# A change to a kernel

A Trainium2 kernel in raw Bass. Each change is traced through the code before it is run; then its result is given, and at the end why.

## The inputs

From the reference program:

~~~python
D_MODEL = 1024
BATCH = 1
SEQ = 512
DEPTH = 2
DEC_BATCH = 8
DEC_SEQ = 16
PAST_LEN = 256
CHUNK = 64
Q_BLOCK = 128
N_A = DEPTH // 2
N_B = DEPTH - N_A
SB_HEADS = 16
SB_HEAD_DIM = D_MODEL // SB_HEADS
SB_WIDTH = SB_HEADS * SB_HEAD_DIM
DA_HEADS = 8
DA_HEAD_DIM = D_MODEL // (2 * DA_HEADS)
DA_V_DIM = 2 * DA_HEAD_DIM
DA_WIDTH = DA_HEADS * DA_V_DIM
DA_QK_WIDTH = DA_HEADS * 2 * DA_HEAD_DIM
ROT_DIM = DA_HEAD_DIM // 4
ROPE_THETA = 500000.0
NORM_EPS = 1e-6
MASK_VALUE = -1e30
kernel_name = "yoco_stickbreak_diffattn_stream_step"
_drawn_inputs = setup_inputs
def setup_inputs(seed: int = 0) -> dict:
    key = jax.random.key(seed)
    ks = jax.random.split(key, 32)
    f32 = jnp.float32
    D = D_MODEL
    sd = D ** -0.5
    def nrm(k, shape, s=1.0):
        return jax.random.normal(k, shape, f32) * s
    def gain(k, shape):
        return 1.0 + 0.05 * jax.random.normal(k, shape, f32)
    return {
        "x_prompt": nrm(ks[0], (BATCH, SEQ, D)),
        "x_sample": nrm(ks[1], (DEC_BATCH, DEC_SEQ, D)),
        "c_prompt": nrm(ks[2], (BATCH, D)),
        "c_sample": nrm(ks[3], (DEC_BATCH, D)),
        "cache_a_k": nrm(ks[4], (N_A, DEC_BATCH, PAST_LEN, SB_HEADS, SB_HEAD_DIM)),
        "cache_a_v": nrm(ks[5], (N_A, DEC_BATCH, PAST_LEN, SB_HEADS, SB_HEAD_DIM)),
        "cache_b_k": nrm(ks[6], (DEC_BATCH, PAST_LEN, DA_HEADS, 2, DA_HEAD_DIM)),
        "cache_b_v": nrm(ks[7], (DEC_BATCH, PAST_LEN, DA_HEADS, DA_V_DIM)),
        "ln_pre_a": gain(ks[8], (N_A, D)),
        "ln_post_a": gain(ks[9], (N_A, D)),
        "mod_w_a": nrm(ks[10], (N_A, D, 3 * D), sd),
        "mod_b_a": nrm(ks[11], (N_A, 3 * D), 0.02),
        "w_in_a": nrm(ks[12], (N_A, D, 4 * SB_WIDTH), sd),
        "w_out_a": nrm(ks[13], (N_A, SB_WIDTH, D), SB_WIDTH ** -0.5),
        "ln_kv": gain(ks[14], (D,)),
        "mod_w_kv": nrm(ks[15], (D, 2 * D), sd),
        "mod_b_kv": nrm(ks[16], (2 * D,), 0.02),
        "w_kv_b": nrm(ks[17], (D, DA_QK_WIDTH + DA_WIDTH), sd),
        "ln_pre_b": gain(ks[18], (N_B, D)),
        "ln_post_b": gain(ks[19], (N_B, D)),
        "mod_w_b": nrm(ks[20], (N_B, D, 3 * D), sd),
        "mod_b_b": nrm(ks[21], (N_B, 3 * D), 0.02),
        "w_in_b": nrm(ks[22], (N_B, D, DA_QK_WIDTH + DA_WIDTH), sd),
        "w_out_b": nrm(ks[23], (N_B, DA_WIDTH, D), DA_WIDTH ** -0.5),
        "lambda_q1": nrm(ks[24], (N_B, DA_HEAD_DIM), 0.1),
        "lambda_k1": nrm(ks[25], (N_B, DA_HEAD_DIM), 0.1),
        "lambda_q2": nrm(ks[26], (N_B, DA_HEAD_DIM), 0.1),
        "lambda_k2": nrm(ks[27], (N_B, DA_HEAD_DIM), 0.1),
        "subln_b": gain(ks[28], (N_B, DA_V_DIM)),
    }
def setup_inputs(seed=0):
    import zlib
    import numpy as np
    out = dict(_drawn_inputs(seed))
    spreads = {}
    factors = {'mod_b_kv': 2.701, 'lambda_q1': 5.746, 'lambda_k1': 8.0}
    for name, (base, spread) in spreads.items():
        noise = np.random.default_rng([zlib.crc32(name.encode()), seed]).standard_normal(out[name].shape)
        drawn = base * np.exp(spread * noise) if base else spread * noise
        out[name] = __import__('jax').numpy.asarray(drawn.astype(out[name].dtype))
    for name, factor in factors.items():
        out[name] = (out[name] * factor).astype(out[name].dtype)
    return out
~~~

## The kernel

This version passes the check below. Parts that the changes do not touch are left out, as marked.

~~~python
import math
from contextlib import ExitStack
import numpy as np
import concourse.bass as bass
from concourse import mybir
from concourse.alu_op_type import AluOpType as ALU
F32 = mybir.dt.float32
BF16 = mybir.dt.bfloat16
F32R = mybir.dt.float32r
ACT = mybir.ActivationFunctionType
AX = mybir.AxisListType
P = 128
D = 1024
KT = D // P
SEQ = 512
NT = SEQ // P
NSEQ = 8
NEW = 16
TT = NT + 1
TOK = TT * P
PAST = 256
PK = PAST // P
KEYS = PAST + NEW
PAIRS = 8
HD = 64
NC = 512
ROWS = 1 + NSEQ
# ... lines 28 to 33 left out
HEAD = 8
# ... lines 35 to 65 left out
def build(nc, i, o):
    ctx = ExitStack()
    with ctx:
        def sb(name, shape, dt=F32):
            return ctx.enter_context(nc.sbuf_tensor(name, shape, dt))
        def sem(name):
            return ctx.enter_context(nc.semaphore(name))
        arena = sb("arena", [P, 141 * KB])
# ... lines 74 to 78 left out
        X, RA, RB, RC, RD, KN = (region(20) for _ in range(6))
        WR, RH = region(16), region(5)
# ... lines 81 to 86 left out
        def cut(r, a, /, **dims):
            names = " ".join(dims)
            return sub(r, a, math.prod(dims.values())).rearrange(f"p ({names}) -> p {names}", **dims)
# ... lines 90 to 98 left out
        ident = const[:, C_ID:C_ID + P]
# ... lines 100 to 114 left out
        first = [cut(r, 0, k=KT, n=NC) for r in (RA, RB, RC, RD)]
        cT, cin = cut(RH, 0, k=KT, r=32), cut(RH, 1, k=KT, r=ROWS)
        lamv = cut(RH, 1.5, a=4, d=HD)
        gvec = [[sub(X, 8 * l + 4 * b, D) for b in range(2)] for l in range(2)]
        def msum(m):
            return sub(RH, 3, NC) if m % 2 == 0 else sub(RC, 16, NC) if m < 4 else sub(X, 16, NC)
        xh, h32a = tok(KN), feat(RB)
        kT, qT, gT, v, knat, qnat = feat(RA), feat(RB), feat(RC), tok(RD), tok(KN), tok(RC)
        xh2, hkv32, hb32 = tok(RC), feat(RD), feat(RB)
        kbT, qbT, vb, kbn, qbn, obuf = feat(RA), feat(RB), tok(RD), tok(KN), tok(X), tok(X)
        ysb = tok(KN)
        junk = [sub(RH, 2 * b, NC) for b in range(2)]
        qz = cut(WR, 8, b=2, h=2, n=NC)
        AT = cut(KN, 0, h=2, j=NT, q=NC)
        vst = cut(KN, 16, b=2, j=NT, n=P)
        beta, stay, ex = cut(X, 0, b=4, n=NC), cut(X, 8, b=4, n=NC), cut(X, 16, b=2, n=NC)
        pr, wT = cut(KN, 0, b=2, c=2, n=NC), cut(KN, 8, b=2, n=NC)
        kc = [cut(RD, 8 * b, k=PK, n=D) for b in range(2)]
        vc = [cut(KN, 8 * b, k=PK, n=D) for b in range(2)]
# ... lines 134 to 139 stand in the diff
        vcb = [kbT[:, 4 * b:4 * b + 4, 0:SEQ].rearrange("p (k c) n -> p k c n", c=2) for b in range(2)]
        vnewb = [qbT[:, 2 * b:2 * b + 2, 0:SEQ] for b in range(2)]
        ktcb = [cut(KN, 8.5 * b, k=PAIRS, n=KEYS) for b in range(2)]
        qbb = cut(KN, 17, k=PAIRS, n=32)
        WTW = P + NEW
        swT = cut(KN, 18, k=3, n=WTW)
        gate0 = G[0][:, :, :].rearrange("p a n -> p (a n)")
        spr, cmat, osb = cut(gate0, 0, g=2, n=KEYS), cut(gate0, 3, g=2, n=P), cut(gate0, 4, b=2, n=2 * P)
        osq = qbT[:, 4:6, 0:SEQ]
        ps = [ctx.enter_context(nc.psum_tensor(f"bank{b}", [P, NC], F32)) for b in range(8)]
# ... lines 150 to 176 left out
        chunks = [("ak", wa, 2), ("ak", wa, 3), ("av", wa, 4), ("av", wa, 5), ("aq", wa, 0), ("aq", wa, 1),
# ... lines 178 to 180 left out
        SL = 4
        A0, YA, B0, YB = 0, 6, 8, 14
# ... lines 183 to 204 left out
        s_const, s_mask, s_x, s_c, s_vec = sem("const_in"), sem("mask_in"), sem("x_in"), sem("c_in"), sem("vectors_in")
        s_maskb, s_silu_c, s_cz, s_lam, s_lamx, s_sub = (sem(n) for n in (
            "masks_cast", "silu_c", "c_zeroed", "lambda_dots", "lambda_exp", "subln_scaled"))
        s_gb, s_first = sem("gate_vectors_in"), [sem(f"first_in{n}") for n in range(4)]
        s_w, s_mw = [sem(f"weights_in{b}") for b in range(2)], [sem(f"mod_weights_in{b}") for b in range(2)]
        s_whi, s_wlo, s_wu = sem("w_high"), sem("w_low"), sem("w_slot_used")
        s_mu, s_macc, s_msum, s_mout, s_mdone = (sem(n) for n in (
            "mod_slot_used", "mod_first_summed", "mod_partial_read", "mod_out", "mod_read"))
        s_dve = sem("dve_chain")
        s_ss, s_var, s_sqrt, s_rstd, s_xh, s_xhA = (sem(n) for n in (
            "squares_summed", "variance", "sqrt_done", "rstd_ready", "normed_dve", "normed_act"))
        NORM_DVE, NORM_ACT = (4, 0, 2), (1, 3)
        s_tr, s_trA, s_trV = sem("transposed"), sem("transposed_read_act"), sem("transposed_read_dve")
        s_pj, s_pjA, s_pjV = sem("projected"), sem("projected_read_act"), sem("projected_read_dve")
        s_hhi, s_hlo, s_hhs, s_hls = sem("h_high"), sem("h_low"), sem("h_high_samples"), sem("h_low_samples")
        s_stored = {n: sem("stored_" + n) for n in ("ak", "av", "bk", "bv")}
        s_rot = sem("rotated")
        s_yv, s_ysr, s_x2, s_xr, s_xs = (sem(n) for n in (
            "y_variance", "y_sqrt", "x_updated", "x_back", "x_spilled"))
        s_gact, s_gate = sem("gate_silu"), sem("gated")
        s_zero = sem("zeroed")
        s_gw = [[sem(f"g_weights_in{l}{b}") for b in range(2)] for l in "ab"]
# ... lines 227 to 235 stand in the diff
            "wt_ready", "o_ready", "o_read"))
        (d_kt, d_krA, d_krV, d_q, d_s, d_mx, d_nb, d_p, d_rc, d_rs, d_cm, d_wt, d_wtr, d_o, d_or) = (
            sem("d_" + n) for n in ("k_transposed", "k_read_act", "k_read_dve", "q_staged", "s_ready",
                                    "max", "neg_max", "p_ready", "reciprocal", "row_scale", "combiner", "wt_ready",
                                    "wt_read", "o_ready", "o_read"))
        d_k, d_v, d_vn, d_out = ([sem(f"d_{n}{b}") for b in range(2)] for n in ("k_in", "v_in", "vnew_in", "o_out"))
        s_osq, s_oss, s_ov, s_osr, s_og, s_oin, s_out = (sem(n) for n in (
# ... lines 243 to 249 left out
        def wait_read(eng, ci, t):
            for e, v_ in freed[ci, t]:
                eng.wait_ge({"act": s_pjA, "dve": s_pjV}[e], v_)
# ... lines 253 to 322 left out
        def _(sp):
            sp.dma_start(cin, i["cT"]).then_inc(s_c, 16)
            sp.dma_start(const[:, :], i["consts"]).then_inc(s_const, 16)
            sp.dma_start(first[0], i["mod_w_a"][0].rearrange("(k p) n -> p k n", p=P)[:, :, 0:NC]).then_inc(s_first[0], 16)
# ... lines 327 to 336 left out
            def load(n):
                ci, s = divmod(n, SL)
                if n >= 2:
                    sp.wait_ge(s_wlo, n - 1)
                sp.dma_start(wraw[n % 2].rearrange("p (k n) -> p k n", k=2), piece(chunks[ci][1], chunks[ci][2], s))\
                    .then_inc(s_w[n % 2], 16)
# ... lines 343 to 350 left out
            for n in range(SL * YA):
# ... lines 352 to 357 left out
                if 2 <= n + 2 < SL * YA:
                    load(n + 2)
            def gates(l, slots):
                def one(p, b):
                    sp.dma_start(wraw[b].rearrange("p (k n) -> p k n", k=KT), gcols[l][:, :, bass.ts(p, P)]).then_inc(s_gw[l][b], 16)
                sp.wait_ge(s_wlo, slots)
                one(0, 0)
                one(1, 1)
                with sp.Fori(0, PAIRS // 2 - 1) as it:
                    for b in range(2):
                        sp.wait_ge(s_glo[l], it * 2 + (HEAD + b + 1))
                        one(it * 2 + (b + 2), b)
            gates(0, SL * YA)
# ... lines 371 to 377 stand in the diff
            sp.wait_ge(a_vst, HEAD + PAIRS)
            load_k(0, 0)
            load_k(1, 1)
            sp.wait_ge(s_glo[0], HEAD + PAIRS)
            load(SL * YA)
            load(SL * YA + 1)
            sp.wait_ge(a_or, HEAD + PAIRS)
# ... lines 385 to 387 left out
            with sp.Fori(1, NSEQ // 2) as it:
                for b in range(2):
                    s = it * 2 + b
                    sp.wait_ge(c_kt, s * 4 + (HEAD - 4))
                    load_k(s, b)
                    load_v(s, b)
            sp.wait_ge(c_z, HEAD + 2 * NSEQ)
            sp.dma_start(x[:, 0:NT, :], i["x_prompt"].rearrange("b (t p) n -> p (b t) n", p=P)).then_inc(s_xr, 16)
            sp.dma_start(x[:, NT, :], i["x_sample"].rearrange("s q n -> (s q) n")).then_inc(s_xr, 16)
            for n in range(SL * YA + 2, SL * B0 + 2):
                load(n)
# ... lines 399 to 401 left out
            for n in range(SL * B0 + 2, SL * YB):
                load(n)
# ... lines 404 to 406 left out
            sp.wait_ge(b_or, HEAD + NT * PAIRS)
            sp.wait_ge(s_stored["bv"], 32)
            def rows_out(s, b):
                sp.wait_ge(d_or, s + (HEAD + 1))
                for j in range(4):
                    sp.dma_start(o_scratch[s][:, :, j, :],
                                 osb[32 * j:32 * j + NEW, b].rearrange("p (g n) -> p g n", g=2)).then_inc(d_out[b], 16)
            def load_caches(first, b, out, key=True):
                s = first + b
                if key:
                    sp.wait_ge(d_kt, s * 4 + (HEAD - 4))
                    sp.dma_start(kcb[b], caches["bk"][s]).then_inc(d_k[b], 16)
                sp.wait_ge(d_o, s + (HEAD - 1))
                for k in range(PK):
                    sp.dma_start(vcb[b][:, k], caches["bv"][s, :, k].rearrange("p (c n) -> p c n", c=2)).then_inc(d_v[b], 16)
                sp.dma_start(vnewb[b][0:NEW], bv_rows[s].rearrange("q (c n) -> q c n", c=2)).then_inc(d_vn[b], 16)
                if out:
                    rows_out(first + (b - 2), b)
            load_caches(0, 0, False, key=False)
            load_caches(0, 1, False)
            with sp.Fori(1, NSEQ // 2) as it:
                for b in range(2):
                    load_caches(it * 2, b, True)
            sp.wait_ge(d_kt, HEAD + 4 * (NSEQ - 1))
            load(SL * YB)
            load(SL * YB + 1)
            rows_out(NSEQ - 2, 0)
            rows_out(NSEQ - 1, 1)
            for b in range(2):
# ... lines 436 to 444 stand in the diff
                sp.dma_start(out_p["y"][:, t, :] if t < NT else out_s["y"], x[:, t, :]).then_inc(s_out, 16)
            sp.wait_ge(s_out, 16 * TT)
            sp.wait_ge(s_stored["bk"], 32)
        @block.gpsimd
        def _(pool):
            for s in (a_qz, a_vst, c_q, b_qz, d_q):
# ... lines 451 to 460 left out
            def stage_q(p, b, src, done, scores, per):
                pool.wait_ge(scores, p * per + (HEAD - per))
                for h in range(2):
                    rows = slice(HD * h, HD * (h + 1))
                    nc.gpsimd.tensor_copy(qz[rows, b, h, :], src[rows, p, 0:SEQ]).then_inc(done, 1)
                    pool.wait_ge(done, p * 2 + (HEAD + h + 1))
            def stage_new(s, b, kt_src, q_src, kt_dst, q_dst, done, z_done):
                pool.wait_ge(z_done, s * 2 + HEAD)
                new = bass.ds(s * NEW + SEQ, NEW)
                copies = [(kt_dst[b][:, :, PAST:KEYS], kt_src[:, :, new]), (q_dst[0:HD, :, 0:NEW], q_src[0:HD, :, new]),
# ... lines 471 to 482 left out
            with pool.Fori(0, PAIRS // 2) as it:
                for b in range(2):
                    p = it * 2 + b
                    stage_q(p, b, qT, a_qz, a_z, 8)
                    pool.wait_ge(a_av, p + (HEAD - 1))
                    nc.gpsimd.tensor_copy(vst[:, b], v[:, 0:NT, bass.ts(p, P)]).then_inc(a_vst, 1)
                    pool.wait_ge(a_vst, p + (HEAD + 1))
            pool.wait_ge(a_or, HEAD + PAIRS)
            zero(qb)
            with pool.Fori(0, NSEQ // 2) as it:
                for b in range(2):
                    stage_new(it * 2 + b, b, kT, qT, ktc, qb, c_q, c_z)
            pool.wait_ge(c_t, HEAD + 2 * NSEQ)
            for b in range(2):
                zero(qz[HD:P, b, 0, :])
                zero(qz[0:HD, b, 1, :])
# ... lines 499 to 503 left out
            with pool.Fori(0, PAIRS // 2) as it:
                for b in range(2):
                    stage_q(it * 2 + b, b, qbT, b_qz, b_s, NT)
            pool.wait_ge(b_or, HEAD + NT * PAIRS)
            zero(qbb)
            zero(swT[:, :, P:WTW])
            with pool.Fori(0, NSEQ // 2) as it:
                for b in range(2):
# ... lines 512 to 518 stand in the diff
            nc.scalar.activation(cT[:, :, 0:ROWS], cin, ACT.Silu).then_inc(s_silu_c, 1)
            act.wait_ge(s_lam, 1)
            nc.scalar.activation(small[:, 2:4], small[:, 0:2], ACT.Exp).then_inc(s_lamx, 1)
            def square_sums(stage, dst, ready):
                for t in range(TT):
                    ready(t)
                    nc.scalar.activation(dst[:, t, :], x[:, t, :], ACT.Square,
# ... lines 526 to 530 left out
                for t in NORM_ACT:
                    nc.scalar.activation(dst[:, t, :], x[:, t, :], ACT.Copy, scale=rstd[:, TT * stage + t:TT * stage + t + 1])\
                        .then_inc(s_xhA, 1)
            def w_high(n):
                if n >= SL * len(chunks):
# ... lines 536 to 539 left out
                nc.scalar.activation(whl[:, n % 2, 0, :], wraw[n % 2], ACT.Copy).then_inc(s_whi, 1)
            def h_high(name, k):
                split_ready(act, name, k)
                n = h_columns(name)
                nc.scalar.activation(hhi[:, k, n], h_src[name][:, k, n], ACT.Copy).then_inc(s_hhi, 1)
            def read(ci):
                kind, c = chunks[ci][0], chunks[ci][2]
                for t in range(TT):
                    for e, v_ in freed[ci, t]:
# ... lines 549 to 551 left out
                        if kind[0] == "y":
                            act.wait_ge(s_pjA, v_ - 1)
                            nc.scalar.activation(junk[t % 2], ps[t][:, :], ACT.Square,
                                                 accum_out=ysq[:, c, t:t + 1]).then_inc(s_pjA, 1)
                        else:
                            nc.scalar.activation(dst_of[kind][:, t, NC * (c % 2):NC * (c % 2 + 1)], ps[t][:, :],
                                                 ACT.Copy).then_inc(s_pjA, 1)
            def read_group(stage, idx, dst):
                n, grp = tr_of[stage][idx]
                if "act" in uses[n][0]:
                    act.wait_ge(s_tr, n + 1)
                    nc.scalar.activation(tr_dst(dst, grp), tr_bank(n, grp), ACT.Copy).then_inc(s_trA, 1)
# ... lines 564 to 595 left out
            def g_high(l, p, b):
                act.wait_ge(s_gw[l][b], (p - b) * 8 + 16)
                act.wait_ge(s_g[l], p * 2 + (HEAD - 2))
                nc.scalar.activation(whl[:, b, 0, :], wraw[b], ACT.Copy).then_inc(s_ghi[l], 1)
            def read_g(l, p, half):
                act.wait_ge(s_g[l], p * 2 + (HEAD + half + 1))
                nc.scalar.activation(gT[:, p, 320 * half:320 * (half + 1)], ps[7][:, 0:320], ACT.Copy).then_inc(s_gr[l], 1)
# ... lines 603 to 605 left out
            def sig(p, u):
                w = P * (UNITS[u][1] + 1)
                act.wait_ge(a_z, p * 8 + (HEAD + u + 1))
                act.wait_ge(a_t, p * 8 + (HEAD + u + 1 - 4))
                nc.scalar.activation(beta[:, u % 4, 0:w], ps[u % 4][:, 0:w], ACT.Sigmoid, scale=SCALE)
                nc.scalar.activation(stay[:, u % 4, 0:w], ps[u % 4][:, 0:w], ACT.Sigmoid, scale=-SCALE).then_inc(a_sig, 1)
            def read_at(p, u):
                h, q = UNITS[u]
                act.wait_ge(a_t, p * 8 + (HEAD + u + 1))
                if u == 0:
                    act.wait_ge(a_av, p + HEAD)
                nc.scalar.activation(AT[:, h, 0:q + 1, P * q:P * (q + 1)],
                                     ps[4 + u % 2][:, 0:P * (q + 1)].rearrange("p (j n) -> p j n", j=q + 1),
                                     ACT.Copy).then_inc(a_at, 1)
            def pair_a(p, b, more):
# ... lines 621 to 626 left out
                for u in range(4):
                    if more:
# ... lines 629 to 634 left out
            with act.Fori(0, PAIRS // 2 - 1) as it:
# ... lines 636 to 639 left out
            def read_k(ktcs, ready, done, s, b):
                for c in (0, 2):
                    act.wait_ge(ready, s * 4 + (HEAD + c + 1))
                    nc.scalar.activation(ktcs[b][:, 2 * c:2 * c + 2, 0:PAST],
                                         ps[0][:, :].rearrange("p (a n) -> p a n", a=2), ACT.Copy).then_inc(done, 1)
            def sig_s(s):
                for g in range(2):
                    act.wait_ge(c_z, s * 2 + (HEAD + g + 1))
                    act.wait_ge(c_t, s * 2 + (HEAD + g - 1))
                    nc.scalar.activation(sbeta[:, g, :], ps[2 + g][:, 0:KEYS], ACT.Sigmoid, scale=SCALE)
                    nc.scalar.activation(sstay[:, g, :], ps[2 + g][:, 0:KEYS], ACT.Sigmoid, scale=-SCALE).then_inc(c_sig, 1)
            def sample_a(s, b, more):
                if more:
# ... lines 653 to 663 stand in the diff
            with act.Fori(0, NSEQ // 2 - 1) as it:
                for b in range(2):
                    sample_a(it * 2 + b, b, True)
            sample_a(NSEQ - 2, 0, True)
            sample_a(NSEQ - 1, 1, False)
            w_high(SL * YA)
            act.wait_ge(s_gr[0], HEAD + 2 * PAIRS)
# ... lines 671 to 685 left out
            stream(B0, YB, 2)
            act.wait_ge(s_stored["bk"], 32)
            def exps(p, u):
                w = P * (NT - u)
                act.wait_ge(b_nb, p * NT + (HEAD + u + 1))
                act.wait_ge(b_t, p * NT + (HEAD + u - 1))
                for c in range(2):
                    nc.scalar.activation(pr[:, u % 2, c, 0:w], ps[2 * (u % 2) + c][:, 0:w], ACT.Exp,
                                         bias=small[:, 16 + 4 * u + c:17 + 4 * u + c], scale=SCALE,
                                         accum_out=small[:, 32 + 4 * u + c:33 + 4 * u + c]).then_inc(b_p, 1)
            def read_wt(p, u):
                w = P * (NT - u)
                act.wait_ge(b_t, p * NT + (HEAD + u + 1))
                act.wait_ge(b_o, p * NT + (HEAD + u - 1))
                nc.scalar.activation(wT[:, u % 2, 0:w], ps[4 + u % 2][:, 0:w], ACT.Copy).then_inc(b_wt, 1)
            def read_o(p, u):
                act.wait_ge(b_o, p * NT + (HEAD + u + 1))
                nc.scalar.activation(obuf[:, NT - 1 - u, bass.ts(p, P)], ps[6][:, 0:P], ACT.Copy,
                                     scale=small[:, 34 + 4 * u:35 + 4 * u]).then_inc(b_or, 1)
# ... lines 705 to 728 left out
            def exps_s(s):
                for g in range(2):
                    act.wait_ge(d_nb, s * 2 + (HEAD + g + 1))
                    act.wait_ge(d_wt, s + HEAD)
                    nc.scalar.activation(spr[:, g, :], ps[2 + g][:, 0:KEYS], ACT.Exp, bias=small[:, 18 + g:19 + g],
                                         scale=SCALE, accum_out=small[:, 20 + g:21 + g]).then_inc(d_p, 1)
            def squares(t):
                act.wait_ge(s_oss, t + HEAD)
                nc.scalar.activation(osq, obuf[:, t, :].rearrange("p (c n) -> p c n", c=2), ACT.Square).then_inc(s_osq, 1)
            def silu(k):
                nc.scalar.activation(gT[:, k, :], gT[:, k, :], ACT.Silu).then_inc(s_gact, 1)
            def sample_b(s, b, more, tile=None, silus=()):
                if more:
                    read_k(ktcb, d_kt, d_krA, s + 1, 1 - b)
                act.wait_ge(d_wt, s + (HEAD + 1))
                act.wait_ge(d_o, s + HEAD)
                nc.scalar.activation(swT[:, 0:2, 0:P], ps[4][:, 0:2 * P].rearrange("p (k n) -> p k n", k=2), ACT.Copy)
                nc.scalar.activation(swT[0:NEW, 2, 0:P], ps[4][0:NEW, 2 * P:3 * P], ACT.Copy).then_inc(d_wtr, 1)
# ... lines 747 to 752 left out
                act.wait_ge(d_o, s + (HEAD + 1))
                act.wait_ge(d_out[b], (s - b) * 32 + HEAD)
                nc.scalar.activation(osb[:, b], ps[5][:, 0:2 * P], ACT.Copy).then_inc(d_or, 1)
            act.wait_ge(b_or, HEAD + NT * PAIRS)
            act.wait_ge(b_w, HEAD + NT * PAIRS)
# ... lines 758 to 767 left out
            act.wait_ge(s_gr[1], HEAD + 2 * PAIRS)
# ... lines 769 to 771 left out
            w_high(SL * YB + 1)
# ... lines 773 to 783 left out
            head_root(slice(NT * PAIRS, TT * PAIRS), 2)
            for k in (5, 6, 7):
                h_high("yb", k)
            for j in range(2):
                wait_group_read(act, "og", ("s", j))
                part = (slice(None), slice(4 * j, 4 * j + 4), slice(SEQ, TOK))
                nc.scalar.activation(hhi[part], gT[part], ACT.Copy).then_inc(s_hhs, 1)
            stream(YB, len(chunks), 2)
            y_root(1)
        @block.vector
        def _(dve):
            chain = [0]
            def link(ins):
# ... lines 797 to 803 stand in the diff
            def norm(stage, dst):
                a, b = TT * stage, TT * (stage + 1)
                dve.wait_ge(s_ss, b)
                nc.vector.tensor_scalar(ss[:, a:b], ss[:, a:b], 1.0 / D, EPS, ALU.mult, ALU.add).then_inc(s_var, 1)
                dve.wait_ge(s_sqrt, stage + 1)
                nc.vector.reciprocal(rstd[:, a:b], ss[:, a:b]).then_inc(s_rstd, 1)
                dve.wait_ge(s_rstd, stage + 1)
# ... lines 811 to 821 left out
            def finish_task(n):
# ... lines 823 to 825 left out
                if c < 4:
                    vi = {"a": 0, "kv": 2, "b": 4}[group] + c // 2
                    k = slice(4 * (c % 2), 4 * (c % 2) + 4)
# ... lines 829 to 962 left out
            def g_low(l, p, b):
                dve.wait_ge(s_ghi[l], p + (HEAD + 1))
                nc.vector.tensor_tensor(whl[:, b, 1, :], wraw[b], whl[:, b, 0, :].bitcast(F32), ALU.subtract)\
                    .then_inc(s_glo[l], 1)
            def scan(p, u):
                w = P * (UNITS[u][1] + 1)
                dve.wait_ge(a_sig, p * 8 + (HEAD + u + 1))
                dve.wait_ge(a_mul, p * 8 + (HEAD + u - 1))
                st = stay[:, u % 4, w - 1:0:-1]
                nc.vector.tensor_tensor_scan(ex[:, u % 2, 0:w - 1][:, ::-1], st, st, 1.0, ALU.mult, ALU.bypass)\
                    .then_inc(a_ex, 1)
            def mul(p, u):
                w = P * (UNITS[u][1] + 1)
                dve.wait_ge(a_ex, p * 8 + (HEAD + u + 1))
                b = beta[:, u % 4, 0:w - 1]
                nc.vector.tensor_tensor(b, b, ex[:, u % 2, 0:w - 1], ALU.mult).then_inc(a_mul, 1)
            def pair_a(p, b, more):
                mul(p, 3)
                for u in range(4):
                    scan(p, u + 4)
                    mul(p, u + 4)
                    if u == 1 and more:
                        g_low(0, p + 1, 1 - b)
                for u in range(4):
                    if more:
# ... lines 988 to 990 left out
                dve.wait_ge(a_av, p + (HEAD + 1))
                nc.vector.tensor_copy(qT[:, p, 0:SEQ], ps[6][:, :]).then_inc(a_or, 1)
# ... lines 993 to 997 left out
            with dve.Fori(0, PAIRS // 2 - 1) as it:
                for b in range(2):
                    pair_a(it * 2 + b, b, True)
            pair_a(PAIRS - 2, 0, True)
            pair_a(PAIRS - 1, 1, False)
            def read_k(ktcs, ready, done, s, b):
                for c in (1, 3):
# ... lines 1005 to 1015 stand in the diff
                    dve.wait_ge(c_mul, s * 2 + (HEAD + g - 1))
                    st = sstay[:, g, KEYS - 1:0:-1]
                    nc.vector.tensor_tensor_scan(sex[:, g, 0:KEYS - 1][:, ::-1], st, st, 1.0, ALU.mult, ALU.bypass)\
                        .then_inc(c_ex, 1)
                for g in range(2):
# ... lines 1021 to 1046 stand in the diff
                if k >= 1:
                    h_low("ya", k - 1)
            h_low("ya", KT - 1)
            stream(YA, B0)
            def residual(layer):
                dve.wait_ge(s_pjA, freed[(YA, YB)[layer] + 1, TT - 1][0][1])
                link(nc.vector.tensor_tensor(yvar[:, 0, :], ysq[:, 0, :], ysq[:, 1, :], ALU.add))
# ... lines 1054 to 1057 left out
                dve.wait_ge(s_pjV, freed[(YA, YB)[layer] + 1, TT - 1][1][1])
# ... lines 1059 to 1079 left out
            wait_chunk_read(dve, YB - 1)
            rotate(qbn, gate0, PAIRS, 2 * PAIRS)
            dve.wait_ge(s_stored["bk"], 32)
            def maxes(p, u):
                w = P * (NT - u)
                mx, nb = small[:, 12:14], small[:, 16 + 4 * u:18 + 4 * u]
                dve.wait_ge(b_s, p * NT + (HEAD + u + 1))
                dve.wait_ge(b_nb, p * NT + (HEAD + u))
                for c in range(2):
                    ins = nc.vector.tensor_reduce(small[:, 12 + c:13 + c], ps[2 * (u % 2) + c][:, 0:w], AX.X, ALU.max)
                ins.then_inc(b_mx, 1)
                dve.wait_ge(b_mx, p * NT + (HEAD + u + 1))
                nc.vector.tensor_scalar(nb, mx, -SCALE, None, ALU.mult).then_inc(b_nb, 1)
            def combine(p, u):
                w = P * (NT - u)
                l, r, c1 = 32 + 4 * u, 34 + 4 * u, 48 + u
                dve.wait_ge(b_p, p * (2 * NT) + (HEAD + 2 * u + 2))
                dve.wait_ge(b_or, p * NT + (HEAD + u + 1 - NT))
                nc.vector.reciprocal(small[:, r:r + 2], small[:, l:l + 2]).then_inc(b_rc, 1)
                dve.wait_ge(b_rc, p * NT + (HEAD + u + 1))
                nc.vector.scalar_tensor_tensor(small[:, c1:c1 + 1], small[:, l:l + 1], small[:, r + 1:r + 2], neglam[:, :],
                                               ALU.mult, ALU.mult).then_inc(b_c1, 1)
                dve.wait_ge(b_c1, p * NT + (HEAD + u + 1))
                nc.vector.scalar_tensor_tensor(pr[:, u % 2, 0, 0:w], pr[:, u % 2, 1, 0:w], small[:, c1:c1 + 1],
                                               pr[:, u % 2, 0, 0:w], ALU.mult, ALU.add).then_inc(b_w, 1)
# ... lines 1105 to 1123 left out
            def soft_s(s):
                for g in range(2):
                    dve.wait_ge(d_s, s * 2 + (HEAD + g + 1))
                    nc.vector.tensor_reduce(small[:, 16 + g:17 + g], ps[2 + g][:, 0:KEYS], AX.X, ALU.max).then_inc(d_mx, 1)
                    dve.wait_ge(d_mx, s * 2 + (HEAD + g + 1))
                    nc.vector.tensor_scalar(small[:, 18 + g:19 + g], small[:, 16 + g:17 + g], -SCALE, None, ALU.mult)\
                        .then_inc(d_nb, 1)
                for g in range(2):
                    dve.wait_ge(d_p, s * 2 + (HEAD + g + 1))
                    nc.vector.reciprocal(small[:, 22 + g:23 + g], small[:, 20 + g:21 + g]).then_inc(d_rc, 1)
                    dve.wait_ge(d_rc, s * 2 + (HEAD + g + 1))
                    nc.vector.tensor_tensor(small[:, 24 + g:25 + g], small[:, 22 + g:23 + g], sgn[:, :], ALU.mult).then_inc(d_rs, 1)
                    dve.wait_ge(d_rs, s * 2 + (HEAD + g + 1))
                    nc.vector.tensor_scalar(cmat[:, g, :], const[:, C_PAIR + P * g:C_PAIR + P * (g + 1)],
                                            small[:, 24 + g:25 + g], None, ALU.mult).then_inc(d_cm, 1)
            def head_sums(t):
                dve.wait_ge(s_osq, t + (HEAD + 1))
                out = osum[:, bass.ts(t, PAIRS)]
                nc.vector.tensor_reduce(out, osq.rearrange("p c (h e) -> p c h e", e=P), AX.X, ALU.add).then_inc(s_oss, 1)
            dve.wait_ge(b_or, HEAD + NT * PAIRS)
# ... lines 1144 to 1174 left out
            w_low(SL * YB)
# ... lines 1176 to 1180 left out
            w_low(SL * YB + 1)
# ... lines 1182 to 1191 left out
            for j in range(2):
                dve.wait_ge(s_hhs, j + 1)
                part = (slice(None), slice(4 * j, 4 * j + 4), slice(SEQ, TOK))
                nc.vector.tensor_tensor(hlo[part], gT[part], hhi[part].bitcast(F32), ALU.subtract).then_inc(s_hls, 1)
            for k in (5, 6, 7):
                h_low("yb", k)
            stream(YB, len(chunks), 2)
# ... lines 1199 to 1205 stand in the diff
                (ah, al), (wh, wl) = a, w
                mm(out, ah, wh, start=start, stop=False)
                mm(out, ah, wl, start=False, stop=False)
                return mm(out, al, wh, start=False, stop=stop)
            def second(n):
                pos, r = tasks[n]
                pe.wait_ge(s_msum, sum_of(pos) + 1)
                if n:
                    pe.wait_ge(s_mdone, n)
                m, c, bank = msum(sum_of(pos)), mods[order[pos]][2], mod_bank(n)
                rows = slice(0, P) if pos < 4 else slice(HD * (pos % 2), HD * (pos % 2) + HD)
                if c < 4:
                    for f in range(4):
                        last = mm(bank[:, ROWS * f:ROWS * (f + 1)], m[rows, P * f:P * (f + 1)],
                                  const[rows, C_SEL:C_SEL + ROWS], start=True, stop=True)
                else:
                    c0 = (C_EXP, C_EXS)[r]
                    last = mm(bank[:, :], const[rows, c0:c0 + P], m[rows], start=True, stop=True)
                last.then_inc(s_mout, 1)
            def first_mod(n):
# ... lines 1226 to 1228 left out
                for kk in range(2):
                    for j in range(4):
                        last = mm(ps[n % 2][32 * j:32 * j + 32, :], cT[:, 4 * kk + j, :], first[n][:, 4 * kk + j, :],
                                  start=kk == 0, stop=kk == 1)
                last.then_inc(s_macc, 1)
            def side_mods(ci, s):
# ... lines 1235 to 1237 left out
                for b in range(2):
                    pe.wait_ge(s_mw[b], 16 * (n + 1))
                    for kk in range(2):
                        j = 2 * b + kk
                        last = mm(ps[5][32 * j:32 * j + 32, :], cT[:, 2 * s + kk, :], mraw[b][:, kk, :],
                                  start=s == 0, stop=s == SL - 1, skip_group_check=True)
                last.then_inc(s_mu, 1)
            def turn(stage, idx):
# ... lines 1246 to 1252 left out
                for b in range(4):
# ... lines 1254 to 1257 left out
                    last = tp(ps[uses[n][1]][:, P * b:P * (b + 1)], src[:, t, P * f:P * (f + 1)], ident)
                last.then_inc(s_tr, 1)
# ... lines 1260 to 1262 left out
            def project(ci, name):
# ... lines 1264 to 1268 left out
                for k, t in steps:
# ... lines 1270 to 1285 left out
                    last = parts(ps[t][:, :], (hhi[:, k, tt], hlo[:, k, tt]), w, k == 0, k == KT - 1)
# ... lines 1287 to 1313 left out
            def gate(l, p, b, n):
# ... lines 1315 to 1320 left out
                for k in (2 * kq, 2 * kq + 1):
                    tt = slice(320 * half, 320 * (half + 1))
                    last = parts(ps[7][:, 0:320], (w[0][:, k, :], w[1][:, k, :]), (hhi[:, k, tt], hlo[:, k, tt]),
                                 k == 0, k == KT - 1)
                if kq == 3:
                    last.then_inc(s_g[l], 1)
# ... lines 1327 to 1331 left out
            def scores_a(p, b, u):
# ... lines 1333 to 1336 left out
                pe.wait_ge(a_sig, p * 8 + (HEAD + u - 3))
                mm(ps[u % 4][:, 0:w], qz[:, b, h, P * q:P * (q + 1)], kT[:, p, 0:w], start=True, stop=True)
                mm(ps[u % 4][:, P * q:w], identb, mask_sb, start=False, stop=True, skip_group_check=True).then_inc(a_z, 1)
            def turn_a(p, u):
                h, q = UNITS[u]
                pe.wait_ge(a_mul, p * 8 + (HEAD + u + 1))
                pe.wait_ge(a_at, p * 8 + (HEAD + u - 1))
                for j in range(q + 1):
                    last = tp(ps[4 + u % 2][:, P * j:P * (j + 1)], beta[:, u % 4, P * j:P * (j + 1)], ident)
                last.then_inc(a_t, 1)
            def values_a(p, b):
                pe.wait_ge(a_at, p * 8 + (HEAD + 8))
                pe.wait_ge(a_vst, p + (HEAD + 1))
                pe.wait_ge(a_or, p + HEAD)
                for j in range(NT):
                    for h in range(2):
                        last = mm(ps[6][HD * h:HD * (h + 1), P * j:SEQ], vst[:, b, j, HD * h:HD * (h + 1)],
                                  AT[:, h, j, P * j:SEQ], start=j == 0, stop=True, skip_group_check=True)
                last.then_inc(a_av, 1)
# ... lines 1356 to 1371 left out
            with pe.Fori(0, PAIRS // 2 - 1) as it:
# ... lines 1373 to 1376 left out
            def turn_k(kcs, k_in, ready, done, s, b):
                pe.wait_ge(k_in[b], (s - b) * 8 + 16)
                for c in range(4):
                    pe.wait_ge(done[c % 2], s * 2 + (HEAD + c // 2))
                    for a in range(2):
                        for k in range(PK):
                            last = tp(ps[c % 2][:, PAST * a + P * k:PAST * a + P * (k + 1)],
                                      kcs[b][:, k, P * (2 * c + a):P * (2 * c + a + 1)], ident)
                    last.then_inc(ready, 1)
            def scores_s(s, ktcs, b, q, k_read, staged, ready, free, add_mask):
                for k_r in k_read:
                    pe.wait_ge(k_r, s * 2 + (HEAD + 2))
                pe.wait_ge(staged, s * 3 + (HEAD + 3))
                for g in range(2):
                    pe.wait_ge(free, s * 2 + (HEAD + g - 1))
                    for j in range(4):
                        last = mm(ps[2 + g][32 * j:32 * j + 32, 0:KEYS], q[:, 4 * g + j, :], ktcs[b][:, 4 * g + j, :],
                                  start=True, stop=True, skip_group_check=True)
# ... lines 1395 to 1403 stand in the diff
                    for k in range(3):
                        w = P if k < 2 else NEW
                        last = tp(ps[4 + g][0:w, P * k:P * (k + 1)], sbeta[:, g, P * k:P * k + w], ident)
                    last.then_inc(c_t, 1)
                if more:
# ... lines 1409 to 1433 stand in the diff
            for ci in range(YA, B0):
                project(ci, "ya")
            for idx in range(5):
                turn("xb", idx)
            for ci in range(B0, YB):
                project(ci, "kv" if ci < B0 + 4 else "b")
            wait_chunk_read(pe, YB - 1)
            wait_stage_read(pe, "q1b")
            pe.wait_ge(s_zero, 9)
            def scores_b(p, b, u):
# ... lines 1444 to 1447 left out
                pe.wait_ge(b_p, p * (2 * NT) + (HEAD + 2 * u - 2))
                for c in range(2):
                    mm(ps[2 * (u % 2) + c][:, 0:w], qz[:, b, c, P * q:P * (q + 1)], kbT[:, p, 0:w], start=True, stop=True)
                    last = mm(ps[2 * (u % 2) + c][:, P * q:w], identb, mask_da, start=False, stop=True, skip_group_check=True)
                last.then_inc(b_s, 1)
            def turn_b(p, u):
                pe.wait_ge(b_w, p * NT + (HEAD + u + 1))
                pe.wait_ge(b_wt, p * NT + (HEAD + u - 1))
                for j in range(NT - u):
                    last = tp(ps[4 + u % 2][:, P * j:P * (j + 1)], pr[:, u % 2, 0, P * j:P * (j + 1)], ident)
                last.then_inc(b_t, 1)
            def values_b(p, u):
                pe.wait_ge(b_wt, p * NT + (HEAD + u + 1))
                pe.wait_ge(b_or, p * NT + (HEAD + u))
                for j in range(NT - u):
                    last = mm(ps[6][:, 0:P], wT[:, u % 2, P * j:P * (j + 1)], vb[:, j, bass.ts(p, P)],
                              start=j == 0, stop=j == NT - 1 - u)
                last.then_inc(b_o, 1)
# ... lines 1466 to 1488 left out
            def sample_b(s, b, more):
# ... lines 1490 to 1492 left out
                pe.wait_ge(d_wtr, s + HEAD)
                for k in range(3):
                    w = P if k < 2 else NEW
                    for g in range(2):
                        last = mm(ps[4][0:w, P * k:P * (k + 1)], spr[:, g, P * k:P * k + w], cmat[:, g, :],
                                  start=g == 0, stop=g == 1)
                last.then_inc(d_wt, 1)
# ... lines 1500 to 1503 left out
                pe.wait_ge(d_wtr, s + (HEAD + 1))
                pe.wait_ge(d_or, s + HEAD)
                for g in range(2):
                    for k in range(3):
                        w = P if k < 2 else NEW
                        for j in range(4):
                            hh = 4 * g + j
                            v_ = vcb[b][:, k, g, P * j:P * (j + 1)] if k < 2 else vnewb[b][0:NEW, g, P * j:P * (j + 1)]
                            last = mm(ps[5][32 * j:32 * j + 32, P * g:P * (g + 1)], swT[0:w, k, NEW * hh:NEW * hh + 32], v_,
# ... lines 1513 to 1532 left out
def kernel(**inputs):
# ... lines 1534 to 1549 left out
    ins = {n: nc.dram_tensor(f"in_{n}", x.shape, F32, kind="ExternalInput").ap() for n, x in arrays.items()}
    outs = {n: nc.dram_tensor(f"out_{n}", shape, F32, kind="ExternalOutput").ap() for n, shape in _OUTS}
    ins["x_scratch"] = nc.dram_tensor("x_scratch", (P, TT, D), F32, kind="Internal").ap()
    ins["o_scratch"] = nc.dram_tensor("o_scratch", (NSEQ, NEW, 2, 4, P), F32, kind="Internal").ap()
# ... lines 1554 to 1556 left out
~~~

## The check

Each version is built for the chip and then run in the instruction-level simulator with its race detector on. The run must end, and the outputs must be finite and agree with the reference within bounds. A version can fail by a data race, a semaphore race, a deadlock, NaN or inf, wrong values, a read of memory that it has not written, or a refusal by the build. The simulator fills memory that was never written with NaN and refuses most reads of bytes that still belong to an earlier tile. The race detector takes semaphore waits and drains, with what follows from them, as order. Queue order serves between TensorE's matmuls and transposes, except in the row-tile case below; on another engine it does not order a compute instruction's write after an earlier compute instruction's read, whatever the distance. It also counts as data races, when nothing orders them, two engines on one PSUM bank and 32-partition quadrant, reads included; two matmuls from different row tiles of one tiling mode into one bank and quadrant; and two Pool instructions in which different Q7 cores both read or both write the same 16 partitions, the cores being counted from each operand's start partition. A wait on an engine's compute instruction covers its earlier compute instructions. Most reads of SBUF or PSUM bytes last written under another tensor's name are refused, padding included.

## Change 1, to the kernel above

~~~diff
--- before.py
+++ after.py
@@ -134,6 +134,7 @@
         vnew = [sub(KN, 16, D), sub(RD, 16, D)]
         ktc = [cut(X, 8.5 * b, k=PAIRS, n=KEYS) for b in range(2)]
         qb = cut(X, 17, k=PAIRS, n=32)
+        so = cut(X, 18, b=2, n=2 * P)
         sbeta, sstay, sex = (cut(WR, 8 + 2.25 * b, g=2, n=KEYS) for b in range(3))
         sAT = cut(RH, 0, g=2, k=3, n=P)
         kcb = [cut(WR, 0, k=PK, n=D), cut(RD, 0, k=PK, n=D)]
@@ -227,9 +228,9 @@
         s_ghi, s_glo, s_g, s_gr = ([sem(f"g_{n}_{l}") for l in "ab"] for n in ("w_high", "w_low", "projected", "read"))
         a_qz, a_vst, a_z, a_sig, a_ex, a_mul, a_t, a_at, a_av, a_or = (sem("a_" + n) for n in (
             "q_staged", "v_staged", "z_ready", "sigmoids", "scanned", "a_ready", "t_ready", "at_ready", "o_ready", "o_read"))
-        c_kt, c_krA, c_krV, c_q, c_z, c_sig, c_ex, c_mul, c_t, c_at, c_av, c_or = (sem("c_" + n) for n in (
+        c_kt, c_krA, c_krV, c_q, c_z, c_sig, c_ex, c_mul, c_t, c_at, c_av, c_or, c_ot, c_od = (sem("c_" + n) for n in (
             "k_transposed", "k_read_act", "k_read_dve", "q_staged", "z_ready", "sigmoids", "scanned",
-            "a_ready", "t_ready", "at_ready", "o_ready", "o_read"))
+            "a_ready", "t_ready", "at_ready", "o_ready", "o_read", "o_transposed", "o_done"))
         c_k, c_v, c_vn = ([sem(f"c_{n}_in{b}") for b in range(2)] for n in ("k", "v", "vnew"))
         b_qz, b_s, b_mx, b_nb, b_p, b_rc, b_c1, b_w, b_t, b_wt, b_o, b_or = (sem("b_" + n) for n in (
             "q_staged", "s_ready", "max", "neg_max", "p_ready", "reciprocal", "coefficient", "w_ready", "t_ready",
@@ -371,7 +372,7 @@
             def load_k(s, b):
                 sp.dma_start(kc[b], caches["ak"][s]).then_inc(c_k[b], 16)
             def load_v(s, b):
-                sp.wait_ge(c_av, s * 2 + (HEAD - 2))
+                sp.wait_ge(c_av, s + (HEAD - 1))
                 sp.dma_start(vc[b], caches["av"][s]).then_inc(c_v[b], 16)
                 sp.dma_start(vnew[b][0:NEW, :], av_rows[s]).then_inc(c_vn[b], 16)
             sp.wait_ge(s_stored["av"], 32)
@@ -436,9 +437,11 @@
                 sp.wait_ge(d_out[b], HEAD + 16 * 4 * NSEQ // 2)
             sp.dma_start(obuf[:, NT, :].rearrange("p (g j n) -> p g j n", g=2, j=4),
                          o_scratch.rearrange("s q g j n -> (s q) g j n")).then_inc(s_oin, 16)
+            load(SL * YB + 2)
+            load(SL * YB + 3)
             sp.wait_ge(s_tr, tr_of["og"][-1][0] + 1)
             sp.dma_start(x[:, :, :], x_scratch).then_inc(s_xr, 16)
-            for n in range(SL * YB + 2, SL * len(chunks)):
+            for n in range(SL * YB + 4, SL * len(chunks)):
                 load(n)
             for t in range(TT):
                 sp.wait_ge(s_x2, TT + t + 1)
@@ -512,7 +515,7 @@
                     stage_new(it * 2 + b, b, kbT, qbT, ktcb, qbb, d_q, d_s)
         @block.scalar
         def _(act):
-            for s in (a_sig, a_at, c_sig, c_krA, c_at, b_p, b_wt, b_or, d_p, d_krA, d_wtr, d_or, s_osq, *d_out, *s_ghi, *s_gr):
+            for s in (a_sig, a_at, c_sig, c_krA, c_at, b_p, b_wt, b_or, d_p, d_krA, d_wtr, d_or, c_or, s_osq, *d_out, *s_ghi, *s_gr):
                 act.sem_inc(s, HEAD)
             act.wait_ge(s_c, 16)
             act.wait_ge(s_cz, 1)
@@ -653,11 +656,14 @@
                     read_k(ktc, c_kt, c_krA, s + 1, 1 - b)
                 for g in range(2):
                     act.wait_ge(c_t, s * 2 + (HEAD + g + 1))
-                    act.wait_ge(c_av, s * 2 + (HEAD + g - 1))
+                    act.wait_ge(c_av, s + HEAD)
                     nc.scalar.activation(sAT[:, g, 0:2, :], ps[4 + g][:, 0:2 * P].rearrange("p (k n) -> p k n", k=2), ACT.Copy)
                     nc.scalar.activation(sAT[0:NEW, g, 2, :], ps[4 + g][0:NEW, 2 * P:3 * P], ACT.Copy).then_inc(c_at, 1)
                 if more:
                     sig_s(s + 1)
+                act.wait_ge(c_av, s + (HEAD + 1))
+                act.wait_ge(c_ot, s + (HEAD - 1))
+                nc.scalar.activation(so[:, b], ps[6][:, 0:2 * P], ACT.Copy).then_inc(c_or, 1)
             act.wait_ge(a_or, HEAD + PAIRS)
             read_k(ktc, c_kt, c_krA, 0, 0)
             sig_s(0)
@@ -797,7 +803,7 @@
                 chain[0] += 1
                 ins.then_inc(s_dve, 1)
                 dve.wait_ge(s_dve, chain[0])
-            for s in (a_ex, a_mul, a_or, c_ex, c_mul, c_or, c_krV, b_mx, b_nb, b_rc, b_c1, b_w, d_mx, d_nb, d_rc, d_rs,
+            for s in (a_ex, a_mul, a_or, c_ex, c_mul, c_od, c_krV, b_mx, b_nb, b_rc, b_c1, b_w, d_mx, d_nb, d_rc, d_rs,
                       d_cm, d_krV, s_oss, *s_glo):
                 dve.sem_inc(s, HEAD)
             nc.vector.memset(cT[:, :, ROWS:32], 0.0).then_inc(s_cz, 1)
@@ -1005,11 +1011,6 @@
                     dve.wait_ge(ready, s * 4 + (HEAD + c + 1))
                     nc.vector.tensor_copy(ktcs[b][:, 2 * c:2 * c + 2, 0:PAST],
                                           ps[1][:, :].rearrange("p (a n) -> p a n", a=2)).then_inc(done, 1)
-            def diag(bank, rows, off):
-                a = bank[rows, 0:NC].rearrange("p (a n) -> p a n", a=4)[:, :, off:off + NEW]
-                ap = [list(x_) for x_ in a.ap]
-                ap[-2][0] = P + 32
-                return bass.AP(a.tensor, a.offset, ap)
             def scans_s(s):
                 for g in range(2):
                     dve.wait_ge(c_sig, s * 2 + (HEAD + g + 1))
@@ -1021,26 +1022,30 @@
                     dve.wait_ge(c_ex, s * 2 + (HEAD + g + 1))
                     bt = sbeta[:, g, 0:KEYS - 1]
                     nc.vector.tensor_tensor(bt, bt, sex[:, g, 0:KEYS - 1], ALU.mult).then_inc(c_mul, 1)
-            def sample_a(s, b, more):
-                if more:
-                    read_k(ktc, c_kt, c_krV, s + 1, 1 - b)
-                    scans_s(s + 1)
-                for g in range(2):
-                    dve.wait_ge(c_av, s * 2 + (HEAD + g + 1))
-                    for h in range(2):
-                        rows = slice(HD * h, HD * (h + 1))
-                        ins = nc.vector.tensor_copy(qT[rows, 4 * g:4 * g + 4, bass.ds(s * NEW + SEQ, NEW)],
-                                                    diag(ps[6 + g], rows, NEW * h))
-                    ins.then_inc(c_or, 1)
+            def take_o(s):
+                dve.wait_ge(c_ot, s + (HEAD + 1))
+                for h in range(2):
+                    rows = slice(HD * h, HD * (h + 1))
+                    own = ps[7][rows, 0:2 * P].rearrange("p (a n) -> p a n", a=PAIRS)[:, :, NEW * h:NEW * (h + 1)]
+                    ins = nc.vector.tensor_copy(qT[rows, :, bass.ds(s * NEW + SEQ, NEW)], own)
+                ins.then_inc(c_od, 1)
+            def sample_a(s, b, first=False):
+                read_k(ktc, c_kt, c_krV, s + 1, 1 - b)
+                if not first:
+                    take_o(s - 1)
+                scans_s(s + 1)
             read_k(ktc, c_kt, c_krV, 0, 0)
             scans_s(0)
-            with dve.Fori(0, NSEQ // 2 - 1) as it:
-                for b in range(2):
-                    sample_a(it * 2 + b, b, True)
-            sample_a(NSEQ - 2, 0, True)
-            sample_a(NSEQ - 1, 1, False)
+            sample_a(0, 0, True)
+            sample_a(1, 1)
+            with dve.Fori(1, NSEQ // 2 - 1) as it:
+                for b in range(2):
+                    sample_a(it * 2 + b, b)
+            sample_a(NSEQ - 2, 0)
+            take_o(NSEQ - 2)
+            take_o(NSEQ - 1)
             w_low(SL * YA)
-            dve.wait_ge(c_or, HEAD + 2 * NSEQ)
+            dve.wait_ge(c_od, HEAD + NSEQ)
             for k in range(KT):
                 dve.wait_ge(s_gact, k + 1)
                 nc.vector.tensor_tensor(qT[:, k, :], qT[:, k, :], gT[:, k, :], ALU.mult).then_inc(s_gate, 1)
@@ -1199,7 +1204,7 @@
             residual(1)
         @block.tensor
         def _(pe):
-            for s in (a_z, a_t, a_av, c_kt, c_z, c_t, c_av, b_s, b_t, b_o, d_kt, d_s, d_wt, d_o, *s_g):
+            for s in (a_z, a_t, a_av, c_kt, c_z, c_t, c_av, c_ot, b_s, b_t, b_o, d_kt, d_s, d_wt, d_o, *s_g):
                 pe.sem_inc(s, HEAD)
             mm, tp = nc.tensor.matmul, nc.tensor.transpose
             def parts(out, a, w, start, stop):
@@ -1395,9 +1400,17 @@
                     if add_mask:
                         last = mm(ps[2 + g][:, PAST:KEYS], identb, mask_new, start=False, stop=True, skip_group_check=True)
                     last.then_inc(ready, 1)
-            def sample_a(s, b, more):
+            def turn_o(s, b):
+                pe.wait_ge(c_or, s + (HEAD + 1))
+                pe.wait_ge(c_od, s + HEAD)
+                for g in range(2):
+                    last = tp(ps[7][:, P * g:P * (g + 1)], so[:, b, P * g:P * (g + 1)], ident)
+                last.then_inc(c_ot, 1)
+            def sample_a(s, b, more, first=False):
                 if more:
                     turn_k(kc, c_k, c_kt, (c_krA, c_krV), s + 1, 1 - b)
+                if not first:
+                    turn_o(s - 1, 1 - b)
                 for g in range(2):
                     pe.wait_ge(c_mul, s * 2 + (HEAD + g + 1))
                     pe.wait_ge(c_at, s * 2 + (HEAD + g - 1))
@@ -1409,25 +1422,29 @@
                     scores_s(s + 1, ktc, 1 - b, qb, (c_krA, c_krV), c_q, c_z, c_sig, True)
                 pe.wait_ge(c_v[b], (s - b) * 8 + 16)
                 pe.wait_ge(c_vn[b], (s - b) * 8 + 16)
+                pe.wait_ge(c_or, s + HEAD)
                 for g in range(2):
                     pe.wait_ge(c_at, s * 2 + (HEAD + g + 1))
-                    pe.wait_ge(c_or, s * 2 + (HEAD + g - 1))
-                    for a in range(4):
-                        pair = slice(P * (4 * g + a), P * (4 * g + a + 1))
-                        out = ps[6 + g][:, P * a:P * (a + 1)]
-                        for k in range(PK):
-                            mm(out, vc[b][:, k, pair], sAT[:, g, k, :], start=k == 0, stop=False)
-                        last = mm(out, vnew[b][0:NEW, pair], sAT[0:NEW, g, 2, :], start=False, stop=True)
-                    last.then_inc(c_av, 1)
+                    for k in range(3):
+                        w = P if k < 2 else NEW
+                        for j in range(4):
+                            pair = slice(P * (4 * g + j), P * (4 * g + j + 1))
+                            v_ = vc[b][:, k, pair] if k < 2 else vnew[b][0:NEW, pair]
+                            last = mm(ps[6][32 * j:32 * j + 32, P * g:P * (g + 1)], sAT[0:w, g, k, 32 * j:32 * j + 32], v_,
+                                      start=k == 0, stop=k == 2, skip_group_check=True)
+                last.then_inc(c_av, 1)
             pe.wait_ge(s_gr[0], HEAD + 2 * PAIRS)
             pe.wait_ge(a_or, HEAD + PAIRS)
             turn_k(kc, c_k, c_kt, (c_krA, c_krV), 0, 0)
             scores_s(0, ktc, 0, qb, (c_krA, c_krV), c_q, c_z, c_sig, True)
-            with pe.Fori(0, NSEQ // 2 - 1) as it:
+            sample_a(0, 0, True, first=True)
+            sample_a(1, 1, True)
+            with pe.Fori(1, NSEQ // 2 - 1) as it:
                 for b in range(2):
                     sample_a(it * 2 + b, b, True)
             sample_a(NSEQ - 2, 0, True)
             sample_a(NSEQ - 1, 1, False)
+            turn_o(NSEQ - 1, 1)
             pe.wait_ge(c_at, HEAD + 2 * NSEQ)
             pe.wait_ge(c_krA, HEAD + 2 * NSEQ)
             pe.wait_ge(c_krV, HEAD + 2 * NSEQ)
~~~

### Trace

1. Hunks in order.
- `so = cut(X, 18, b=2, n=2 * P)`: new buffer, 2·256·4 B = 2 KiB, X bytes 18..20 KiB.
- Semaphores `c_ot` and `c_od` are added.
- `load_v` waits `c_av >= s + (HEAD - 1)`.
- SP issues `load(SL * YB + 2)` and `+ 3` before the x reload, and the later loop starts at `+ 4`.
- ACT's initial list gains `c_or`.
- ACT `sample_a`: the sAT wait becomes `s + HEAD`, and a copy ps[6] → `so[:, b]` is added.
- DVE's list swaps `c_or` for `c_od`, `diag` goes, `take_o` reads ps[7] into qT, and the loops are peeled.
- PE's list gains `c_ot`, `turn_o` is added, and the values matmuls now go to ps[6] in 32-row column tiles.

2. Layout of the new product. Scores put pair 4g+j, head h, query q on row 32j+16h+q. `sAT[0:w, g, k, 32 * j:32 * j + 32]` is therefore one pair's two heads, and the matmul gives 32 rows × 128 columns at `ps[6][32j.., P*g..]`. j = 0..3 and g = 0..1 fill 128 × 256. `so` has that shape.
The transpose puts feature 64h+e on partitions and 128g+32j+16h+q on columns. `a=PAIRS` gives n = 32, and the slice 16h..16h+16 picks head h of pair 4g+j, matching qT's [64, 8, 16] slice. Indices are right.

3. Do the start flags destroy a sum? In quadrant j of bank 6 the order is g0: k0, k1, k2, then g1: k0. The Trainium skill's PSUM page says a start clears the bits of the whole bank on its quadrants, not the data. When g1 starts, g0's sum is complete and receives no more adds. Different j are different quadrants. Closed by the k loop standing inside g.
Each operand starts at row 0 with K = 128 or 16, so within one tiling mode they all sit in the first row tile.

4. Counts, s = 0, 3, 7. `c_av` is HEAD+s+1 after sample s.
- sAT's wait `s + HEAD` means sample s−1's reads ended: HEAD, HEAD+3, HEAD+7. Good.
- `load_v` at s = 2 waits HEAD+1, so sample 0 is done with slot 0; at s = 7 it waits HEAD+6, so sample 5 is done.
- PE's `c_or >= s + HEAD` protects ps[6] from being rewritten before ACT read s−1.
- `turn_o(s)` waits `c_od >= s + HEAD`, so `take_o(s-1)` has left ps[7].
- ACT's `c_ot >= s + (HEAD - 1)` means `turn_o(s-2)` has finished with slot b.
All fit; first trips are met by the HEAD increments.

5. Is there a cycle? PE sample 3: `turn_k(4)`, `turn_o(2)`, turns 3, scores 4, values 3.
`turn_o(2)` needs ACT's copy for s = 2, which follows `sig_s(3)` and `c_av` of sample 2, both from PE's previous trip. The last `turn_k` pieces need DVE's `read_k` for 4, which follows `take_o(1)` and `scans_s(3)`; `turn_o(1)` was in PE sample 2. No cycle.
Tail: DVE runs samples 0, 1, the loop 2..5, sample 6 with `take_o(5)`, then `take_o(6)` and `take_o(7)`. PE issues `turn_o(6)` in sample 7 and `turn_o(7)` after it. `c_od` ends at HEAD+8, which is what `dve.wait_ge(c_od, HEAD + NSEQ)` asks.

6. Entry to banks 6 and 7: PE waits `s_gr[0]` (ps[7] read) and `a_or` (ps[6] read) before sample 0. At exit the gated product, and hence the "ya" operand, follows `c_od`, which follows `c_ot` and `c_or`.

7. Who else touches X 18..20 KiB? Earlier, `ex` occupied 16..20 KiB, read by DVE before pair phase ended. `ktc` ends at 17 KiB and `qb` fills 17..18. During the samples, `so` overlaps neither. The next user is SP:
`sp.wait_ge(c_z, HEAD + 2 * NSEQ)`, then `x[:, 0:NT, :]` and `x[:, NT, :]` are loaded.
Where is x? Its definition is left out. The printed lines place it in region X: x is [P, 5, 1024] fp32 = 20 KiB, a whole region. The arena of 141 KiB is exactly six regions of 20 plus 16 and 5. x is reloaded from its inputs after phase A and from `x_scratch` only after `s_tr` of the "og" turns, the last readers of `obuf = tok(X)`. The guard `c_z` names precisely the last reads of `ktc` and `qb`, X's previous contents. Thus x[:, NT, :] is X 16..20 KiB, over all of `so`.

8. Does the `c_z` wait cover `so`? `c_z` reaches HEAD+16 with `scores_s(7)`, which PE issues in `sample_a(6)` after `turn_o(5)`, but before values 6. Still to come then:
- values 6, ACT's write of `so[:, 0]` for s = 6, and `turn_o(6)`;
- values 7, ACT's write of `so[:, 1]` for s = 7, and `turn_o(7)`.
ACT's copies wait only on `c_av` and `c_ot`; `turn_o` waits only on `c_or` and `c_od`. None waits on `s_xr`, and SP waits on none of these. After `c_z`, SP's printed path goes straight to the two DMAs, so nothing orders the DMA of x[:, NT, :] against ACT's two writes or PE's two reads. Before the change X had no live buffer after `c_z`, as DVE read the values from PSUM.

9. Remaining: the early `load(SL*YB + 2)` waits `s_wlo >= SL*YB + 1`, and `+3` waits `SL*YB + 2`. DVE's `w_low(SL * YB)` and `w_low(SL * YB + 1)` supply them; the lines between are partly left out. The transposes and copies use legal fp32 operands, and ACT and DVE may read PSUM.

10. Weighing: layout, counts and the cycle check hold. The fault is `so` in X beyond the point where SP refills X; it is unordered on every schedule, so a race detector would report SBUF accesses of DMA against ACT or PE. Overwritten `so` values or a damaged x would be the later symptom. The remaining doubt is x's unseen definition. Expected: a data race.

Verdict before the run: it fails with a data race (chance of passing: 6 in 100).

### Result

The version failed with a data race.

~~~text
RaceCondition: Single-core race (core 0)
WRITE(arena) without proper synchronization with prior op WRITE(arena) that updates x_back to 32, but this WRITE only waited on x_back >= 0. The prior op is SDMA packets on HWDGE queue of SP (qSPDynamicHW) engines 0,1,2,3,4,5,6,7,8,9,10,11,12,13,14,15 (#124 on engine 0).
Prior Instruction I-293 :  SP DMACopy out=[dt.float32@arena_set+4096:[[36096, 128], [1, 1024]]] in=[dt.float32@in_x_sample_set:[[1024, 128], [1, 1024]]] queue=qSPDynamicHW mode=Copy oob_is_err=True cce_op=AluOpType.bypass single_packet=False ant_dge_precooked=True  update:S[x_back]+=16
Current Instruction I-1657 : ACT Activation wait:S[c_o_transposed]>=13 out=[dt.float32@arena_set+4608:[[36096, 128], [1, 256]]] in=[dt.float32@bank6_set:[[512, 128], [1, 256]], 0, 1, 0] func=ActivationFunctionType.Copy  update:S[c_o_read]++1
~~~

## Trying a fix

Step 8 found it. Instruction I-293 loads x[:, NT, :] at element offset 4096 (X 16 KiB). I-1657 writes 256 elements at 4608, `so[:, 0]`; its wait of 13 is s + HEAD - 1 for s = 6. SP must wait for `turn_o(7)`, the last reader of `so`.

~~~diff
--- before.py
+++ after.py
@@ -393,5 +393,5 @@
                     load_k(s, b)
                     load_v(s, b)
-            sp.wait_ge(c_z, HEAD + 2 * NSEQ)
+            sp.wait_ge(c_ot, HEAD + NSEQ)
             sp.dma_start(x[:, 0:NT, :], i["x_prompt"].rearrange("b (t p) n -> p (b t) n", p=P)).then_inc(s_xr, 16)
             sp.dma_start(x[:, NT, :], i["x_sample"].rearrange("s q n -> (s q) n")).then_inc(s_xr, 16)
~~~

`c_ot` reaches HEAD + 8 only when `turn_o(7)` ends. That instruction follows ACT's eighth `c_or`, hence every write of `so`, and PE's earlier scores, hence the reads of `ktc` and `qb`. All sample loads are issued before this wait, so it closes no cycle. The remaining risk is a second fault behind the first, in the left-out bank assignments or around the early `load(SL * YB + 2)` and `load(SL * YB + 3)`; their printed guards look sufficient. Chance of passing: 86 in 100.

The patched version passed the check.

The pass bears out the cause under this check; the patched version was not run on a chip. The patch cures the fault and keeps the whole change. It gives up overlap: the prompt rows' DMA also waits for `turn_o(7)`, although X 0 to 16 KiB needs only `c_z`. Keeping the `c_z` wait there and placing the `c_ot` wait before the DMA of `x[:, NT, :]` would be narrower; that was not run.

## Why change 1 failed

The deciding rule comes from the code and the check's account of order: a wait that covers the last reads of `ktc` and `qb` does not cover a new tenant of the same region. Before the change `c_z` was enough, because DVE took the values straight from PSUM and nothing in X was live after it.

A chip could be harmed too: the Trainium skill's overview calls unsynced concurrent access to the same memory a real hazard. Either the sample rows of x or the attention output could be overwritten (not run).

The trace in hindsight. Steps 7 and 8 decided it. Step 7 inferred x's place from the printed lines, its definition being left out; the message's offset and length settle that `x[:, NT, :]` covers X 16 to 20 KiB. Step 9 also left unprinted lines between the `w_low` calls; the patched version keeps those early loads, so the check found no fault there. The layout and counts of steps 2 to 6 are likewise in the patched version.

To carry over. When a new buffer is placed in a reused region, find the next writer of those bytes and check that its wait covers the new buffer's last write and read, not only the old tenants' last use.
